# A change to a kernel

A Trainium2 kernel in Tile. Each change is traced through the code before it is run; then its result is given, and at the end why.

## The inputs

From the reference program:

~~~python
D_MODEL = 2048
BATCH = 1
SEQ = 256
DEPTH = 1
DEC_BATCH = 8
DEC_SEQ = 4
PAST_LEN = 2048
PAGE_SIZE = 128
HEAD_DIM = 128
HEADS_PER_GROUP = 4
GROUPS = ((128, 1), (512, 4), (2048, 16))
N_GROUPS = 3
N_ATT_HEADS = N_GROUPS * HEADS_PER_GROUP
ATT_WIDTH = N_ATT_HEADS * HEAD_DIM
ATT_OUT = HEADS_PER_GROUP * HEAD_DIM
BAND = 128
ATT_SCALE = HEAD_DIM ** -0.5
Q_BLOCK = 128
D_CONV = D_MODEL
CONV_W = 3
D_FF = 5632
LN_EPS = 1e-5
ALPHA = (2.0 * DEPTH) ** 0.25
BETA = (8.0 * DEPTH) ** -0.25
kernel_name = 'hybrid_shortconv_dilated_swa_convffn_step'
_drawn_inputs = setup_inputs
def setup_inputs(seed: int = 0) -> dict:
    key = jax.random.key(seed)
    ks = jax.random.split(key, 24)
    f32 = jnp.float32
    def nrm(k, shape, scale):
        return jax.random.normal(k, shape, f32) * scale
    col_scale = jnp.concatenate([jnp.full((sz,), sc, f32) for sz, sc in
                                 zip(_proj_sizes(), (BETA, 1.0, 1.0, 1.0, 1.0, BETA, 1.0, 1.0))])
    w_in = nrm(ks[0], (D_MODEL, sum(_proj_sizes())), D_MODEL ** -0.5) * col_scale
    kv_shape = lambda win: (DEC_BATCH, min(win, PAST_LEN), 2, HEADS_PER_GROUP, HEAD_DIM)
    return {
        'x_prompt': nrm(ks[1], (BATCH, SEQ, D_MODEL), 1.0),
        'x_sample': nrm(ks[2], (DEC_BATCH, DEC_SEQ, D_MODEL), 1.0),
        'state_conv_mix': nrm(ks[3], (DEC_BATCH, CONV_W - 1, D_CONV), 1.0),
        'cache_kv0': nrm(ks[4], kv_shape(GROUPS[0][0]), 1.0),
        'cache_kv1': nrm(ks[5], kv_shape(GROUPS[1][0]), 1.0),
        'cache_kv2': nrm(ks[6], kv_shape(GROUPS[2][0]), 1.0),
        'state_conv_ffn': nrm(ks[7], (DEC_BATCH, CONV_W - 1, D_FF), 1.0),
        'w_in': w_in,
        'w_conv_mix': nrm(ks[8], (CONV_W, D_CONV), CONV_W ** -0.5),
        'w_branch_a': nrm(ks[9], (D_CONV, D_MODEL), BETA * D_CONV ** -0.5),
        'w_branch_b': nrm(ks[10], (ATT_OUT, D_MODEL), BETA * ATT_OUT ** -0.5),
        'w_out': nrm(ks[11], (D_MODEL, D_MODEL), BETA * D_MODEL ** -0.5),
        'ln1_g': 1.0 + nrm(ks[12], (D_MODEL,), 0.02),
        'ln1_b': nrm(ks[13], (D_MODEL,), 0.02),
        'w_up': nrm(ks[14], (D_MODEL, 2 * D_FF), BETA * D_MODEL ** -0.5),
        'w_conv_ffn': nrm(ks[15], (CONV_W, D_FF), CONV_W ** -0.5),
        'w_down': nrm(ks[16], (D_FF, D_MODEL), BETA * D_FF ** -0.5),
        'ln2_g': 1.0 + nrm(ks[17], (D_MODEL,), 0.02),
        'ln2_b': nrm(ks[18], (D_MODEL,), 0.02),
    }
def setup_inputs(seed=0):
    import zlib
    import numpy as np
    out = dict(_drawn_inputs(seed))
    spreads = {}
    factors = {'ln1_g': 7.991, 'ln1_b': 7.592, 'ln2_g': 8.015, 'ln2_b': 8.047}
    for name, (base, spread) in spreads.items():
        noise = np.random.default_rng([zlib.crc32(name.encode()), seed]).standard_normal(out[name].shape)
        drawn = base * np.exp(spread * noise) if base else spread * noise
        out[name] = __import__('jax').numpy.asarray(drawn.astype(out[name].dtype))
    for name, factor in factors.items():
        out[name] = (out[name] * factor).astype(out[name].dtype)
    return out
~~~

## The kernel

This version passes the check below. Parts that the changes do not touch are left out, as marked.

~~~python
import math
from contextlib import ExitStack
import numpy as np
import concourse.bass as bass
import concourse.tile as tile
from concourse import mybir
from concourse._compat import with_exitstack
F32 = mybir.dt.float32
F32R = mybir.dt.float32r
AF = mybir.ActivationFunctionType
ALU = mybir.AluOpType
AX = mybir.AxisListType
PSUM = bass.MemoryType.PSUM
P = 128
D = 2048
KD = D // P
SEQ = 256
NB, NT = 8, 4
NS = NB * NT
T = SEQ + NS
H = T // 2
HG = H + 1
HX = 2 * HG + 2
FF = 5632
KF = FF // P
HK = KD // 2
THIRDS = (16, 16, 12)
NG, NH = 3, 4
DIL = (1, 4, 16)
BAND = 128
SCALE = P**-0.5
EPS = 1e-5
ALPHA = 2.0**0.25
UW = SEQ + 2 + NB * (NT + 2)
YW = UW - 2
BIG = 1e30
SW = NG * P + NG * NS
NC = 4
NI = SEQ // NC
NW = P // NC
NQ = P // 32
MB = 1 + 2 + 2
SLOPE = [[float(np.float32(2.0 ** (-8.0 * (g * NH + j + 1) / (NG * NH)))) for j in range(NH)] for g in range(NG)]
C_ID = 0
C_SB = C_ID + P
C_BM = C_SB + SW
C_TM = C_BM + NB * NS
C_M0 = C_TM + NT
C_M1 = C_M0 + NG * P
C_W = C_M1 + NG * 2 * P
R_WCM = 0
R_WCF = R_WCM + KD * 3
R_LN = R_WCF + KF * 3
R_SM = R_LN + 4 * KD
R_SF = R_SM + KD * 2 * NB
R_W = R_SF + KF * 2 * NB
NB_QKV = 3 * NG * NH
N_CT = 18
N_REST = 48
N_PIECE = 2
N_WARM = 17
PACE = 12, 13
LATER = 3
N_MOVES = 7
SUM_R = 0, 1, 2, 3
SUM_ALL = 4, 5, 6, 7, 12, 13, 14, 15
PLAIN = range(8, 12)
OUT_ORDER = (0, 2), (2, 2), (4, 2), (8, 2), (6, 2), (10, 2), (12, 2), (14, 2)
N_FILL = 3, 14
MEAN_HI, MEAN_LO, DEV_HI, DEV_LO = range(0, P, 32)
@with_exitstack
def layer_kernel(ctx: ExitStack, tc: tile.TileContext, ins, outs):
    nc = tc.nc
    pe, dve, act, pool, sp = nc.tensor, nc.vector, nc.scalar, nc.gpsimd, nc.sync
    big = ctx.enter_context(tc.tile_pool(name="big", bufs=1))
    wp = ctx.enter_context(tc.tile_pool(name="wp", bufs=3))
    wk = ctx.enter_context(tc.tile_pool(name="wk", bufs=2))
    ps = ctx.enter_context(tc.tile_pool(name="ps", bufs=5, space=PSUM))
    uid = [0]
    def nm(s):
        uid[0] += 1
        return f"{s}_{uid[0]}"
    def sb(pl, shape, tag, dt=F32, bufs=None):
        return pl.tile(shape, dt, tag=tag, name=nm(tag), bufs=bufs)
    def acc(half=H):
        return sb(ps, [P, half, 2], "acc")
    def h2(ap):
        return ap.rearrange("p (h a) -> p h a", h=2)
    def h3(ap):
        return ap.rearrange("p k (h a) -> p k h a", h=2)
    def t2(ap):
        return ap.rearrange("p (a h) -> p h a", h=2)
    def att(cols=512):
        return sb(ps, [P, cols], "att", bufs=2)
    def f32(ap):
        return ap.bitcast(F32)
    loads = [0]
    w_load = [None]
    steps_on = [False]
    no_sync = mybir.DependencyInfo(mybir.DependencyClass.NoSync, mybir.DependencyReason.DATA)
    def behind(i, after):
        tc.add_manual_dep(i.ins, after.ins.name, no_sync, reason="pace")
    copies = [(outs["o_rest"][n], ins["rest"][n]) for n in range(N_REST)]
    copies += [(outs["o_" + c][n], ins[c][n]) for n in range(N_CT) for c in ("ck", "cv")]
    def copy_rest(after):
        if copies:
            behind(sp.dma_start(*copies.pop()), after)
    w_split = []
    def half_block(st, k0, n):
        hi = sb(wp, [P, HK, P], "whi", F32R, bufs=4)
        lo = sb(wp, [P, HK, P], "wlo", F32R, bufs=4)
        w_split[:] = split(hi[:, :n, :], lo[:, :n, :], st[:, k0 : k0 + n, :])
        return hi, lo, n
    def weight_list():
        for b in range(3, NB_QKV + 3 * KD):
            yield ins["w_in"][b], KD
        for gate, w, nk in ((0, "w_a", KD), (KD, "w_b", NH)):
            for i in range(KD):
                yield ins["w_in"][NB_QKV + 3 * KD + gate + i], KD
                yield ins[w][i], nk
        for i in range(KD):
            yield ins["w_out"][i], KD
        f = wd = 0
        for nf in THIRDS:
            for _ in range(2 * nf):
                yield ins["w_up"][f], KD
                f += 1
            for _ in range(KD):
                yield ins["w_down"][wd : wd + nf * P * P].rearrange("(p c) -> p c", p=P), nf
                wd += nf * P * P
    w_left = weight_list()
    def prepare():
        src, nk = next(w_left, (None, 0))
        if nk == 0:
            return
        st = sb(wp, [P, KD, P], "wst")
        src = src.rearrange("p (k c) -> p k c", c=P)
        loads[0] += 1
        for k0 in range(0, nk, HK if loads[0] == 1 else nk):
            k = slice(k0, k0 + (HK if loads[0] == 1 else nk))
            d = sp.dma_start(st[:, k, :], src[:, k])
        n = loads[0]
        w_load[0] = d
        if n >= 20 and n % 10 in (0, 3, 7):
            copy_rest(d)
        w_ready.append([half_block(st, k0, min(HK, nk - k0)) for k0 in range(0, nk, HK)])
    last_mm = [None]
    prompt = [None, 0]
    soon, some_time = [], []
    def some_moves(n):
        for _ in range(n):
            for todo in (soon, some_time):
                if todo:
                    todo.pop(0)()
                    break
    def prompt_step():
        some_moves(N_MOVES)
        if prompt[0]:
            prompt[1] -= 1
            if prompt[1] <= 0:
                prompt[1] = next(prompt[0], None)
                if prompt[1] is None:
                    prompt[0] = None
    def product(x):
        w = w_ready.pop(0)
        if not w_ready:
            prepare()
        if steps_on[0]:
            next(steps, None)
        o = acc(x[0].shape[-1])
        mms(o, w, x)
        prompt_step()
        return o.rearrange("p a h -> p h a")
    def mms(out, w, x):
        nk = sum(n for _, _, n in w)
        k = 0
        for hi, lo, n in w:
            for c in range(n):
                xh_k, xl_k = (t[:, k].rearrange("p h a -> p a h") for t in x)
                pe.matmul(out, hi[:, c, :], xh_k, start=k == 0, stop=False)
                pe.matmul(out, hi[:, c, :], xl_k, start=False, stop=False)
                last_mm[0] = pe.matmul(out, lo[:, c, :], xh_k, start=False, stop=k == nk - 1)
                k += 1
    def split(hi, lo, src):
        return act.copy(hi, src), dve.tensor_tensor(lo, src, f32(hi), ALU.subtract)
    ones_d = sb(big, [P, P], "ones_d", F32R)
    ones_p = sb(big, [P, P], "ones_p", F32R)
    pool.memset(f32(ones_d), 1.0 / D)
    pool.memset(f32(ones_p), 1.0 / P)
    zero = sb(wk, [P, T], "cy", F32R, bufs=2)
    dve.memset(f32(zero), 0.0)
    o = sb(ps, [P, T], "acc")
    for _ in range(N_WARM):
        pe.matmul(o, zero[:, :P], zero, start=True, stop=True)
    xh = sb(big, [P, KD, HX], "xh", F32R)[:, :, : 2 * HG].rearrange("p k (h a) -> p k h a", h=2)
    xl = sb(big, [P, KD, HX], "xl", F32R)[:, :, : 2 * HG].rearrange("p k (h a) -> p k h a", h=2)
    x_in = ins["x"].rearrange("p (k t) -> p k t", t=T)
    xs = sb(big, [P, KD, T], "yah")
    w_ready = []
    w_two = sb(big, [P, 2, KD, P], "dd")
    w_two_hi = sb(big, [P, 2, KD, P], "yal", F32R)
    w_two_lo = [sb(wk, [P, 2, HK, P], "cache", F32R, bufs=3) for _ in range(2)]
    w_in_two = ins["w_in"][0:2].rearrange("b p (k c) -> p b k c", c=P)
    w_one = sb(wp, [P, KD, P], "wst")
    w_one_hi, w_one_lo = ([sb(wp, [P, HK, P], n, F32R, bufs=4) for _ in range(2)] for n in ("whi", "wlo"))
    w_in_one = ins["w_in"][2].rearrange("p (k c) -> p k c", c=P)
    for k0 in range(0, KD, N_PIECE):
        k = slice(k0, k0 + N_PIECE)
        if k0 == N_PIECE:
            i_table = act.copy(sb(wk, [P, 2], "wgb", bufs=2), f32(zero[:, :2]))
        i_x = (act if k0 <= N_PIECE else sp).dma_start(xs[:, k], x_in[:, k])
        if k0 == N_PIECE:
            behind(i_x, i_table)
        sp.dma_start(w_two[:, :, k], w_in_two[:, :, k])
        sp.dma_start(w_one[:, k], w_in_one[:, k])
    casts, rests = [], []
    for k0 in range(0, KD, N_PIECE):
        k = slice(k0, k0 + N_PIECE)
        h = slice(k0 % HK, k0 % HK + N_PIECE)
        parts = (
            (xh[:, k, :, :H], xl[:, k, :, :H], xs[:, k].rearrange("p k (a h) -> p k h a", h=2)),
            (w_two_hi[:, :, k], w_two_lo[k0 // HK][:, :, h], w_two[:, :, k]),
            (w_one_hi[k0 // HK][:, h], w_one_lo[k0 // HK][:, h], w_one[:, k]),
        )
        for n, (hi, lo, src) in enumerate(parts):
            if k0 or n == 2:
                casts.append(act.copy(hi, src))
            else:
                for c in range(N_PIECE):
                    e = (slice(None),) * (1 + n) + (slice(c, c + 1),)
                    if n == 0:
                        casts.append(act.copy(hi[e], src[e]))
                    else:
                        rests.append(dve.tensor_copy(hi[e], src[e]))
        rests += [dve.tensor_tensor(lo, src, f32(hi), ALU.subtract) for hi, lo, src in parts]
    for row in (casts, rests):
        for before, i in zip(row, row[1:]):
# ... lines 238 to 240 left out
    def first_three():
        prepare()
        o = [acc() for _ in range(3)]
        def first_w(lo, b, k):
            if b < 2:
                return w_two_lo[k // HK][:, b, k % HK] if lo else w_two_hi[:, b, k]
            return (w_one_lo if lo else w_one_hi)[k // HK][:, k % HK]
        before = None
        for k0 in range(0, KD, N_PIECE):
            for term in range(3):
                for blocks in ((0, 1), (2,)):
                    for k in range(k0, k0 + N_PIECE):
                        xk = x[term == 1][:, k].rearrange("p h a -> p a h")
                        for b in blocks:
                            i = pe.matmul(
                                o[b], first_w(term == 2, b, k), xk,
                                start=k == 0 and term == 0, stop=k == KD - 1 and term == 2,
                            )
                            if before is not None:
                                behind(i, before)
                            before = i
# ... lines 262 to 266 left out
    def pa_take(n):
        pa_at[0] += n
        return pa[:, pa_at[0] - n : pa_at[0]]
# ... lines 270 to 308 left out
    def in_a_row(row):
        for before, i in zip(row, row[1:]):
            behind(i, before)
    def turned(out, src, n_in=P, n_out=P):
        for b in range(0, n_in, 32):
            for a in range(0, n_out, 32):
                behind(dve.transpose(out[b : b + 32, :, a : a + 32], src[a : a + 32, :, b : b + 32]), w_split[1])
            yield
    def to_features(j):
        squares(o_squares, o_two)
        for c in range(NC):
            to = oT.rearrange("p (a h i c) -> p a c h i", a=2, h=2, c=NC // 2)[:, c % 2, c // 2]
            for d in range(0, P, 32):
                move(some_time, (c * 32, d), to[d : d + 32], o_squares[c * 32 : (c + 1) * 32, :, d : d + 32], True)
        some_time.append(lambda: split(h2(ybh[:, j])[:, :, :P], h2(ybl[:, j])[:, :, :P], h2(oT)))
    o_next = []
    def output_row():
        j, v, sums = o_next.pop()
        po = sb(ps, [P, SEQ], "acc")
        row = []
        for h in range(2):
            for b in range(2 + h):
                for c in range(NC):
                    at = slice(c * NW, (c + 1) * NW)
                    row.append(pe.matmul(
                        po[at, h * P : (h + 1) * P], sT[:, 2 * h + b, at], v[:, b if b <= h else 2 + c],
                        start=b == 0, stop=b == 1 + h,
                    ))
# ... lines 337 to 340 left out
    def squares(out, src):
        behind(dve.transpose(out, src), w_split[1])
    def move(todo, quadrants, out, src, on_dve=False):
        if len(set(quadrants)) == 1:
            pool.tensor_copy(out, src)
        elif on_dve:
            todo.append(lambda: behind(dve.tensor_copy(out, src), w_split[1]))
        else:
            todo.append(lambda: behind(act.copy(out, src), w_split[0]))
    def moved(out, src):
        for a in range(0, P, 32):
            for b in range(0, P, 32):
                move(soon, (a, b), out[b : b + 32, :, a : a + 32], src[a : a + 32, :, b : b + 32])
    def prompt_attention(j, q, kT, vT):
        k_class = kT[:, :, :SEQ].rearrange("p g (i c) -> p g c i", c=NC)
        s3 = [att((2 + h) * P) for h in range(2)]
        row = [last_mm[0]]
        for h in range(2):
            near = (1 + h) * P
            for g in range(NG):
                for c in range(NC):
                    at = slice(c * NW, (c + 1) * NW)
                    keys, k = (slice(near + (g - 1) * NI, near + g * NI), k_class[:, g, c]) if g else (
                        slice(0, near), kT[:, 0, :near])
                    row.append(pe.matmul(
                        s3[h][at, keys], q[:, g, h * P + c * NW : h * P + (c + 1) * NW], k, start=True, stop=True
                    ))
        if o_next:
# ... lines 369 to 373 left out
        for h in range(2):
            near = (1 + h) * P
            for g in range(NG):
                at = slice(near + (g - 1) * NI, near + g * NI) if g else slice(0, near)
                dve.scalar_tensor_tensor(
                    s[h][:, at], m_far[:, h, g - 1] if g else m_near[h], -SLOPE[g][j] / SCALE, s3[h][:, at],
                    ALU.mult, ALU.add,
                )
# ... lines 382 to 413 left out
    def far_tile(tile, w, sums, b):
        n = NH // 2
        rows = slice(b * NT, (b + 1) * NT)
        for h in range(2):
            j = slice(h * n, (h + 1) * n)
            t = tile[:, h * n_half : (h + 1) * n_half]
            yield t, t, w[:, j, rows], sums[:, j, :, rows].rearrange("p j q t -> p j t q")
    def near_tile(tile, w, sums, t, b0):
        n = NB // 4
        for h in range(2):
            b = slice(b0 + h * n, b0 + (h + 1) * n)
            yield (
                halves[h], tile[:, h * n_half : (h + 1) * n_half],
                w.rearrange("p j (b t) -> p t b j", t=NT)[:, t, b],
                sums.rearrange("p j q (b t) -> p t b j q", t=NT)[:, t, b],
            )
    def weighted(part, on_act):
        out, t, w, _ = part
        n = w.shape[1], w.shape[2], P
        o, t = (a.rearrange("p (a b c) -> p a b c", a=n[0], b=n[1]) for a in (out, t))
        if on_act:
            for a in range(n[0]):
                for b in range(n[1]):
                    behind(act.activation(o[:, a, b], t[:, a, b], AF.Copy, scale=w[:, a, b : b + 1]), w_split[0])
            return
        behind(pool.tensor_tensor(o, t, w.unsqueeze(3).broadcast_to([P, *n]), ALU.mult), w_split[1])
    def folded(part):
        t, _, _, out = part
        behind(dve.tensor_reduce(
            out, t.rearrange("p (a b q c) -> p a b q c", a=out.shape[1], b=out.shape[2], c=32), AX.X, ALU.add,
            apply_transpose=True,
        ), w_split[1])
    def sample_steps():
# ... lines 447 to 459 left out
        def by_row(t):
            return t.rearrange("p (j r) -> p j r", j=NH)
        def four_parts(out, sums, **flags):
            return [
                pe.matmul(by_row(out[q * 32 : (q + 1) * 32]), sel, sums[:, :, q], **flags) for q in range(NQ)
            ]
        ps_s = []
        def key_sums():
            pk = att(NG * P)
            row = []
            for g in range(NG):
                row += four_parts(pk[:, g * P : (g + 1) * P], sums_k[g], start=True, stop=True)
            ps_s.append(att(NG * NS))
            row += [
                pe.matmul(
                    ps_s[0][j * NS : (j + 1) * NS, k * NS : (k + 1) * NS], q_s[:, k, j, :],
                    k_s[:, k, j, :], start=True, stop=True,
                )
                for k in range(NG) for j in range(NH)
# ... lines 479 to 481 left out
        def by_fours(blocks):
            todo = blocks()
            return lambda: next(todo, None)
        def scores_by_row():
            yield from turned(*(t[:, : NG * P].rearrange("p (g k) -> p g k", g=NG) for t in (s, by_key)))
        def scores():
            dve.tensor_tensor(s[:, : NG * P], s[:, : NG * P], sbias[:, : NG * P], ALU.add)
            dve.tensor_tensor(s[:, NG * P :], ps_s[0], sbias[:, NG * P :], ALU.add)
            st = sb(wk, [P, 4], "st", bufs=4)
            dve.reduce_max(st[:, 0:1], s, AX.X)
            dve.tensor_scalar_mul(st[:, 1:2], st[:, 0:1], -SCALE)
            act.activation(s, s, AF.Exp, bias=st[:, 1:2], scale=SCALE, accum_out=st[:, 2:3])
            dve.reciprocal(st[:, 3:4], st[:, 2:3])
            dve.tensor_scalar_mul(s, s, st[:, 3:4])
        def weights_by_key():
            blocks = sw[1][:, : (NG + 1) * P].rearrange("p (g k) -> p g k", k=P)
            for b in range(0, P, 32):
                n = NG + (b < NG * NS)
                yield from turned(s_key[b : b + 32, :n], blocks[:, :n, b : b + 32], 32)
        def new_values():
            yield from turned(vn, v_s.rearrange("p j g r -> p j (g r)"), NG * NS)
        def output_by_feature():
            yield from turned(oT.unsqueeze(1), o_sb.unsqueeze(1))
        def new_output():
            p = att(P)
            in_a_row([last_mm[0]] + [
                pe.matmul(p[j * NS : (j + 1) * NS], sTn[:, j * NS : (j + 1) * NS], vn[:, j, :], start=True, stop=True)
                for j in range(NH)
            ])
            act.copy(o_sb, p)
        def output():
            po = att(P)
            row = [last_mm[0]]
            for g in range(NG):
                row += four_parts(po, sums_v[g], start=g == 0, stop=g == NG - 1)
            in_a_row(row)
            dve.tensor_tensor(oT, oT, po, ALU.add)
            split(*(h3(t)[:, :, :, P:] for t in (ybh, ybl)), oT.rearrange("p (j a h) -> p j h a", j=NH, h=2))
        for i, o in enumerate(range(0, P, 32)):
            if i == 1:
                dve.tensor_tensor(sel, ident[:, :32], ident[:, 32:64], ALU.add)
# ... lines 523 to 525 left out
        def at(n, what, *args):
            todo.setdefault(n, []).append((what, args))
        tiles = {}
        def load(which, n):
            tiles[which, n] = t = sb(wk, [P, 2048], "cache", bufs=3)
            behind(sp.dma_start(t, ins[which][n]), w_load[0])
        parts = {}
        def multiply(u, h, which, n, t):
            w, sums = (q_s, sums_k) if which == "ck" else (sT.rearrange("p g (j r) -> p g j r", j=NH), sums_v)
            if h:
                pass
            elif n < 2:
                parts[u] = list(near_tile(tiles[which, n], w[:, 0], sums[0], t, n * NB // 2))
            else:
                g, b = 1 + (n - 2) // NB, (n - 2) % NB
                parts[u] = list(far_tile(tiles[which, n], w[:, g], sums[g], b))
            weighted(parts[u][h], h == 1)
        def fold(u, h):
            folded(parts[u][h])
        near = [(n, t) for n in range(2) for t in range(NT)]
        far = [(n, 0) for n in range(2, N_CT)]
        u = 0
        now = LATER
        for which, order in (("ck", far + near), ("cv", near + far)):
            for i, (n, t) in enumerate(order):
                for h in range(2):
                    when = now + (2 * i + h) * PACE[0] // PACE[1]
# ... lines 553 to 576 left out
    for j in range(NH):
        for g in range(NG):
            q = (q_first.pop(0) if q_first else product(x)).rearrange("p h a -> p (a h)")
            act.copy(
                q_all[:, j, g].rearrange("p (h c i) -> p h c i", h=2, c=NC),
# ... lines 582 to 586 left out
            elif j == 1:
                for dst, src in ((prm, ins["prm"]),) if g else ((cst, ins["cst"][:, :C_BM]),):
                    behind(sp.dma_start(dst, src), w_load[0])
            steps_on[0] = j * NG + g >= NH * NG - 1 - LATER
# ... lines 591 to 601 left out
    def conv_in(u, state):
        pool.memset(u[:, 0:2], 0.0)
        tail = u[:, SEQ + 2 :].rearrange("p (b r) -> p b r", b=NB)
        pool.tensor_copy(tail[:, :, 0:2], prm[:, state : state + 2 * NB].rearrange("p (b r) -> p b r", b=NB))
        return u[:, 2 : SEQ + 2], tail[:, :, 2:]
    def conv(u, w0):
        y = sb(wk, [P, YW], "cy", bufs=2)
        act.activation(y, u[:, :YW], AF.Copy, scale=prm[:, w0 : w0 + 1])
        for i in (1, 2):
            dve.scalar_tensor_tensor(y, u[:, i : i + YW], prm[:, w0 + i : w0 + i + 1], y, ALU.mult, ALU.add)
        return y
    def of_tokens(p, s):
        return t2(p), s.rearrange("p b (r h) -> p h b r", h=2)
    def of_halves(t):
        return t[:, :, :P], t[:, :, P:].rearrange("p h (b r) -> p h b r", b=NB)
    def last_rows(dst, u):
        pool.tensor_copy(dst[:, 0:2], u[:, SEQ : SEQ + 2])
        return pool.tensor_copy(
            dst[:, 2:].rearrange("p (b r) -> p b r", b=NB),
            u[:, SEQ + 2 :].rearrange("p (b r) -> p b r", b=NB)[:, :, NT:],
        )
    def gated(out, y, o, add=None):
        yt = y[:, SEQ : SEQ + NB * (NT + 2)].rearrange("p (b r) -> p b r", b=NB)
        for a, b, c in zip(of_halves(h2(out)), of_tokens(y[:, :SEQ], yt[:, :, 2:]), of_halves(o)):
            if add is None:
                dve.tensor_tensor(a, b, c, ALU.mult)
            elif len(a.shape) == 3:
                dve.scalar_tensor_tensor(a, c, add, b, ALU.add, ALU.mult)
            else:
                for h in range(2):
                    dve.scalar_tensor_tensor(a[:, h], c[:, h], add, b[:, h], ALU.add, ALU.mult)
    cm = sb(big, [P, KD, 2 + 2 * NB], "cm")
    for i in range(KD):
        ph = product(x)
        h = sb(wk, [P, T], "h", bufs=2)
        act.copy(h2(h), ph)
        pc = product(x)
        u = sb(wk, [P, UW + 2], "u", bufs=2)
        up, us = conv_in(u[:, :UW], R_SM + i * 2 * NB)
        for a, b, c in zip(of_tokens(up, us), of_halves(h2(h)), of_halves(pc)):
            dve.tensor_tensor(a, b, c, ALU.mult)
        last_rows(cm[:, i], u[:, :UW])
        y = conv(u, R_WCM + i * 3)
        pb = product(x)
        if i == 0:
            yah, yal = (sb(big, [P, KD, T], n, F32R) for n in ("yah", "yal"))
        ya = sb(wk, [P, T], "ya", bufs=2)
        gated(ya, y, pb)
        split(yah[:, i], yal[:, i], ya)
    sp.dma_start(outs["o_cm"].rearrange("p (k r) -> p k r", k=KD), cm)
    ma = dd_all.rearrange("p (k t) -> p k t", t=T)
    for i in range(KD):
        pg = product(x)
        sg = sb(wk, [P, T], "h", bufs=2)
        act.activation(h2(sg), pg, AF.Sigmoid)
        o = product((h3(yah), h3(yal)))
        dve.tensor_tensor(h2(ma[:, i]), h2(sg), o, ALU.mult)
    for _ in steps:
        pass
    steps_on[0] = False
    mxh = sb(big, [P, KD, T], "yah", F32R)
    mxl = sb(big, [P, KD, T], "yal", F32R)
    for i in range(KD):
        pg = product(x)
        sg = sb(wk, [P, T], "h", bufs=2)
        act.activation(h2(sg), pg, AF.Sigmoid)
        o = product((h3(ybh), h3(ybl)))
        m = sb(wk, [P, T], "ya", bufs=2)
        dve.tensor_tensor(h2(m), h2(sg), o, ALU.mult)
        pool.tensor_tensor(m, m, ma[:, i], ALU.add)
        split(mxh[:, i], mxl[:, i], m)
    dd = sb(big, [P, KD, T], "dd")
    lw = sb(wk, [P, 7, T], "cache", bufs=3)
    class Norm:
        def __init__(self, g, b, tail):
            self.g, self.b, self.tail = g, b, tail
            self.s1, self.s2, self.c = (lw[:, k] for k in range(3))
        def first(self, d):
            hi = sb(wk, [P, T], "ya", F32R, bufs=2)
            act.copy(hi, d)
            p = att(T)
            pe.matmul(p, ones_p, hi, start=True, stop=True)
            act.copy(h2(self.c) if self.tail else self.c, t2(p) if self.tail else p)
            dve.tensor_tensor(d, d, p, ALU.subtract)
        def add(self, i, d):
            last = i == KD - 1
            q = self.s2 if i == 0 else sb(wk, [P, T], "cy", bufs=2)
            act.activation(q, d, AF.Square)
            i_sum = None
            if i == 0:
                i_sum = pool.tensor_copy(self.s1, d)
            elif not last or not self.tail:
                pool.tensor_tensor(self.s1, self.s1, d, ALU.add)
                i_sum = pool.tensor_tensor(self.s2, self.s2, q, ALU.add)
            if i == KD - 2:
                act.activation(lw[:, 3, 0:1], q[:, 0:1], AF.Abs_reciprocal_sqrt)
            if i == KD - 1 - self.tail:
                self.w = w = sb(big, [P, 4, T], "ybl", F32R)
                split(w[:, 0:2], w[:, 2:4], lw[:, 0:2])
            if last:
                p = self.p1, self.p2 = att(T), att(T)
                row = [last_mm[0]]
                for k in range(4):
                    row.append(
                        pe.matmul(p[k % 2], ones_d, self.w[:, k], start=k < 2, stop=k >= 2 and not self.tail)
                    )
                if self.tail:
                    row += [pe.matmul(o, f32(ones_d), e, start=False, stop=True) for o, e in zip(p, (d, q))]
                in_a_row(row)
                last_mm[0] = row[-1]
            return i_sum
        def at(self, c, i):
            return prm[:, c + i : c + i + 1]
        def finish(self):
            mu, v, r, t = (lw[:, k] for k in range(3, 7))
            act.copy(mu, self.p1)
            act.activation(t, self.p1, AF.Square)
            dve.scalar_tensor_tensor(v, self.p2, EPS, t, ALU.add, ALU.subtract)
            act.activation(r, v, AF.Abs_reciprocal_sqrt)
            dve.tensor_tensor(t, r, r, ALU.mult)
            dve.scalar_tensor_tensor(t, t, -0.5, v, ALU.mult, ALU.mult)
            dve.scalar_tensor_tensor(r, t, 1.5, r, ALU.add, ALU.mult)
            dve.scalar_tensor_tensor(mu, mu, -1.0, r, ALU.mult, ALU.mult)
            self.r, self.nmr = r, mu
        def factors(self, w):
            g, b = (prm[:, c : c + KD] for c in (self.g, self.b))
            n = KD // 4
            for i in range(0, KD, n):
                k = slice(i, i + n)
                f = sb(wk, [P, n, P], "sw", F32R, bufs=1)
                pool.memset(f32(f), 0.0)
                act.activation(f[:, :, MEAN_HI], g[:, k], AF.Copy, scale=-1.0)
                act.activation(f[:, :, MEAN_LO], g[:, k], AF.Copy, scale=-1.0)
                dve.scalar_tensor_tensor(
                    f[:, :, MEAN_HI + 1], g[:, k], -1.0, f32(f[:, :, MEAN_HI]), ALU.mult, ALU.subtract
                )
                act.copy(f[:, :, DEV_HI], b[:, k])
                act.copy(f[:, :, DEV_LO], b[:, k])
                dve.tensor_tensor(f[:, :, DEV_HI + 1], b[:, k], f32(f[:, :, DEV_HI]), ALU.subtract)
                yield
                p = att(n * P).rearrange("p (k c) -> p k c", k=n)
                for _ in turned(p, f32(f)):
                    pass
                yield
                act.copy(w[:, k], p)
        def prepare(self, i, d, hi, lo):
            return act.activation(hi, d, AF.Copy, scale=self.at(self.g, i)), dve.scalar_tensor_tensor(
                lo, d, self.at(self.g, i), f32(hi), ALU.mult, ALU.subtract
            )
        def finish_out(self, dh, dl, d_plain, w, rows, d_last, g_last, y, out):
            mu, t, r = (lw[:, k] for k in range(2, 5))
            mean, v = self.p1, self.p2
            r0 = sb(ps, [P, T], "acc")
            in_act = [act.activation(t, mean, AF.Square), act.copy(mu, mean)]
            def lower(at, src):
                return dve.tensor_tensor(rows[at : at + 32], src[at : at + 32], f32(rows[at : at + 32]), ALU.subtract)
            in_act.append(act.copy(rows[: MEAN_LO + 32], mean[: MEAN_LO + 32]))
            in_dve = [dve.scalar_tensor_tensor(v, v, EPS, t, ALU.add, ALU.subtract)]
            in_dve.append(lower(MEAN_LO, mean))
            in_act.append(act.activation(r0, v, AF.Abs_reciprocal_sqrt))
            in_act.append(act.activation(t, r0, AF.Square))
            in_dve.append(dve.scalar_tensor_tensor(t, t, -0.5, v, ALU.mult, ALU.mult))
            in_dve.append(dve.scalar_tensor_tensor(r, t, 1.5, r0, ALU.add, ALU.mult))
            in_pe = [last_mm[0]]
            idle = sb(ps, [P, T], "long", bufs=1)
            def fill(n):
                in_pe.extend(pe.matmul(idle, ident_r, dh[:, 0], start=True, stop=True) for _ in range(n))
            def parts(i):
                o = sb(ps, [P, T], "acc")
                if i == KD - 1:
                    in_pe.append(pe.matmul(o, g_last, d_last, start=True, stop=False))
                else:
                    in_pe.append(pe.matmul(o, ident_r, dh[:, i], start=True, stop=False))
                    in_pe.append(pe.matmul(o, ident_r, dl[:, i], start=False, stop=False))
                return o
            def product_r(i, o):
                in_dve.append(dve.tensor_tensor(y[:, i], o, r, ALU.mult))
            early = [(i, parts(i)) for i in SUM_R]
            fill(N_FILL[0])
            in_pe += [pe.matmul(o, w[:, i], rows, start=False, stop=True) for i, o in early]
            fill(N_FILL[1])
            dev = mean
            in_dve.append(dve.tensor_tensor(dev, v, r, ALU.mult))
            in_act.append(act.copy(rows[DEV_HI:], dev[DEV_HI:]))
            for n, (i, o) in enumerate(early):
                if n == 2:
                    in_dve.append(lower(DEV_LO, dev))
                product_r(i, o)
            late = []
            for n, i in enumerate(SUM_ALL):
                late.append((i, parts(i)))
                if n >= 3:
                    i, o = late[n - 3]
                    in_pe.append(pe.matmul(o, w[:, i], rows, start=False, stop=True))
                    product_r(i, o)
            for i, o in late[-3:]:
                in_pe.append(pe.matmul(o, w[:, i], rows, start=False, stop=True))
                product_r(i, o)
            in_pool = []
            for b, op in ((mu, ALU.subtract), (r, ALU.mult)):
                for k0 in range(0, len(PLAIN), 2):
                    k = d_plain[:, k0 : k0 + 2]
                    in_pool.append(pool.tensor_tensor(k, k, b.unsqueeze(1).broadcast_to([P, 2, T]), op))
            for k0, n in OUT_ORDER:
                for i in range(k0, k0 + n):
                    if i in SUM_R:
                        in_act.append(act.activation(y[:, i], y[:, i], AF.Identity, bias=self.at(self.b, i)))
                    elif i in PLAIN:
                        in_act.append(act.activation(
                            y[:, i], d_plain[:, i - PLAIN[0]], AF.Identity, bias=self.at(self.b, i),
                            scale=self.at(self.g, i),
                        ))
                sp.dma_start(out[:, k0 : k0 + n, :], y[:, k0 : k0 + n, :])
            for row in (in_act, in_dve, in_pool, in_pe):
                in_a_row(row)
    n1 = Norm(R_LN, R_LN + KD, False)
    for i in range(KD):
        o = product((h3(mxh), h3(mxl)))
        xf = sb(wk, [P, T], "h", bufs=2)
        pool.tensor_tensor(h2(xf), f32(x[0][:, i]), f32(x[1][:, i]), ALU.add)
        if i == 0:
            dve.scalar_tensor_tensor(h2(dd[:, i]), h2(xf), ALPHA, o, ALU.mult, ALU.add)
            n1.first(dd[:, i])
            for c in range(2):
                split(xh[:, :, c, H], xl[:, :, c, H], prm[:, R_LN + c * KD : R_LN + (c + 1) * KD])
        else:
            dve.scalar_tensor_tensor(xf, xf, ALPHA, n1.c, ALU.mult, ALU.subtract)
            dve.tensor_tensor(h2(dd[:, i]), h2(xf), o, ALU.add)
        act.activation(x[0][:, i], h2(dd[:, i]), AF.Copy, scale=n1.at(n1.g, i))
        dve.scalar_tensor_tensor(
            x[1][:, i], h2(dd[:, i]), n1.at(n1.g, i), f32(x[0][:, i]), ALU.mult, ALU.subtract
        )
        n1.add(i, dd[:, i])
    n1.finish()
    def normed(o):
        w = sb(wk, [P, 2], "wgb", bufs=2)
        act.copy(w, o[:, :, H])
        t = sb(wk, [P, T], "h", bufs=2)
        dve.tensor_tensor(h2(t), o[:, :, :H], h2(n1.r), ALU.mult)
        dve.scalar_tensor_tensor(t, n1.nmr, w[:, 0:1], t, ALU.mult, ALU.add)
        return h2(t), w[:, 1:2]
    cf = sb(big, [P, KF, 2 + 2 * NB], "qk_s")
    f = 0
    n2 = Norm(R_LN + 2 * KD, R_LN + 3 * KD, True)
    n2_w = sb(wk, [P, KD, P], "cache", F32R, bufs=3)
    factors = n2.factors(n2_w)
    ident_r = sb(big, [P, P], "v_s", F32R)
    act.copy(ident_r, ident)
    sums = []
    for part, nf in enumerate(THIRDS):
        gh = sb(big, [P, KD, T], "yah", F32R)
        gl = sb(big, [P, KD, T], "yal", F32R)
        for k in range(nf):
            pa = product(x_gb if part == 0 else x)
            u = sb(wk, [P, UW + 2], "u", bufs=2)
            up, us = conv_in(u[:, :UW], R_SF + f * 2 * NB)
            if part == 0:
                pa, b1 = normed(pa)
                for a, b in zip(of_tokens(up, us), of_halves(pa)):
                    act.activation(a, b, AF.Identity, bias=b1)
            else:
                for a, b in zip(of_tokens(up, us), of_halves(pa)):
                    act.copy(a, b)
            i_rows = last_rows(cf[:, f], u[:, :UW])
            y = conv(u, R_WCF + f * 3)
            act.activation(y, y, AF.Silu)
            pb = product(x_gb if part == 0 else x)
            gf = sb(wk, [P, T], "ya", bufs=2)
            if part == 0:
                gated(gf, y, *normed(pb))
            else:
                gated(gf, y, pb)
            last_split = split(gh[:, k], gl[:, k], gf)
            f += 1
            if part == 1:
                next(factors, None)
            if part == 0:
                with tc.issue_after(i_rows.ins):
                    pool.tensor_tensor(dd[:, k], dd[:, k], n1.r, ALU.mult)
                    pool.tensor_tensor(dd[:, k], dd[:, k], n1.nmr, ALU.add)
                act.activation(dd[:, k], dd[:, k], AF.Identity, bias=n1.at(n1.b, k), scale=n1.at(n1.g, k))
        if f == KF:
            sp.dma_start(outs["o_cf"].rearrange("p (k r) -> p k r", k=KF), cf)
        if f == KF:
            dh, dl = (sb(big, [P, KD, T], n, F32R) for n in ("xh", "xl"))
            n2_rows = sb(big, [P, T], "ybh", F32R)
            pool.memset(f32(n2_rows[DEV_HI:]), 0.0)
            g_last = sb(wk, [P, P], "ya", bufs=2)
            act.activation(g_last, ident, AF.Copy, scale=n2.at(n2.g, KD - 1))
            d_plain = sb(wk, [P, len(PLAIN), T], "sw", bufs=1)
        for i in range(KD):
            o = product((h3(gh), h3(gl)))
            if part == 0:
                for i_x, *before in zip(split(x[0][:, i], x[1][:, i], h2(dd[:, i])), last_split, w_split):
                    for b in before:
                        behind(i_x, b)
                dve.scalar_tensor_tensor(h2(dd[:, i]), h2(dd[:, i]), ALPHA, o, ALU.mult, ALU.add)
            elif f < KF:
                dve.tensor_tensor(h2(dd[:, i]), h2(dd[:, i]), o, ALU.add)
            else:
                if i > 0:
                    i_c = pool.tensor_tensor(dd[:, i], dd[:, i], n2.c, ALU.subtract)
                    if i > 2:
                        behind(i_c, sums[i - 3])
                by_sum = i not in PLAIN
                d = sb(wk, [P, T], "h", bufs=2) if by_sum else d_plain[:, i - PLAIN[0]]
                dve.tensor_tensor(
                    d.rearrange("p (a h) -> p a h", h=2), dd[:, i].rearrange("p (h a) -> p a h", h=2),
                    o.rearrange("p h a -> p a h"), ALU.add,
                )
                if i == 0:
                    n2.first(d)
                sums.append(n2.add(i, d))
                if by_sum and i < KD - 1:
                    n2.prepare(i, d, dh[:, i], dl[:, i])
    yf = sb(big, [P, KD, T], "yah")
    y_out = outs["o_y"].rearrange("p (k t) -> p k t", k=KD)
    n2.finish_out(dh, dl, d_plain, n2_w, n2_rows, d, g_last, yf, y_out)
def _constants():
    c = np.zeros((P, C_W), np.float32)
    c[:, C_ID : C_ID + P] = np.eye(P)
    for g in range(NG):
        for qb, base in ((0, C_M0), (1, C_M1)):
            nk = P * (qb + 1)
            dist = qb * P + np.arange(P)[:, None] - np.arange(nk)[None, :]
            ok = (dist >= 0) & (dist % DIL[g] == 0) & (dist <= BAND * DIL[g])
            c[:, base + g * nk : base + (g + 1) * nk] = np.where(ok, dist, BIG)
    slopes = np.array(SLOPE, np.float64)
    row = np.arange(P)
    rj, rb, rt = row // NS, row % NS // NT, row % NT
    for g in range(NG):
        i = np.arange(P)
        if g == 0:
            dist = P + rt[:, None] - i[None, :]
            ok = dist <= BAND
        else:
            dist = np.broadcast_to(DIL[g] * (P - i)[None, :], (P, P))
            ok = np.ones((P, P), bool)
        v = -slopes[g][rj][:, None] * dist / SCALE
        c[:, C_SB + g * P : C_SB + (g + 1) * P] = np.where(ok, v, -BIG)
        kb, kt = np.arange(NS) // NT, np.arange(NS) % NT
        dist = rt[:, None] - kt[None, :]
        ok = (rb[:, None] == kb[None, :]) & ((dist >= 0) if g == 0 else (dist == 0))
        v = -slopes[g][rj][:, None] * dist * DIL[g] / SCALE
        c[:, C_SB + NG * P + g * NS : C_SB + NG * P + (g + 1) * NS] = np.where(ok, v, -BIG)
    bm = (np.arange(NB)[:, None] == (np.arange(NS) // NT)[None, :]).astype(np.float32)
    c[:, C_BM : C_BM + NB * NS] = bm.reshape(1, -1)
    c[:, C_TM : C_TM + NT] = rt[:, None] == np.arange(NT)[None, :]
    return c
def _blocks(w, order=None):
    k, n = w.shape
    b = w.reshape(k // P, P, n // P, P).transpose(2, 1, 0, 3)
    if order is not None:
        b = b[order]
    return np.ascontiguousarray(b).reshape(-1, P, k)
def _by_feature(a, k):
    a = a.reshape(-1, k, P)
    return a.transpose(2, 1, 0).reshape(P, -1)
def _shapes():
    return {
        "o_y": (P, KD * T),
        "o_k": (NH, P, NG * T),
        "o_v": (NH, P, NG * T),
        "o_cm": (P, KD * (2 + 2 * NB)),
        "o_cf": (P, KF * (2 + 2 * NB)),
        "o_ck": (N_CT, P, 2048),
        "o_cv": (N_CT, P, 2048),
        "o_rest": (N_REST, P, 2048),
    }
# ... lines 971 to 1023 left out
def _collect(r):
    y = r["o_y"].reshape(P, KD, T).transpose(2, 1, 0).reshape(T, D)
    def rows(o, k):
        o = o.reshape(P, k, 2 + 2 * NB).transpose(2, 1, 0).reshape(2 + 2 * NB, k * P)
        return o[:2].reshape(1, 2, k * P), o[2:].reshape(NB, 2, k * P)
    cm_p, cm_s = rows(r["o_cm"], KD)
    cf_p, cf_s = rows(r["o_cf"], KF)
    kv = np.stack([r[n].reshape(NH, P, NG, T).transpose(2, 3, 0, 1) for n in ("o_k", "o_v")], axis=2)
    new = kv[:, SEQ:].reshape(NG, NB, NT, 2, NH, P)
# ... lines 1033 to 1040 left out
    def old(n):
        k = ck[n : n + NB].reshape(NB, P, NH, 4, P).transpose(0, 4, 3, 2, 1)
        v = cv[n : n + NB].reshape(NB, P, NH, 4, P).transpose(0, 1, 3, 2, 4)
        return np.stack([k, v], axis=3)
# ... lines 1045 to 1047 left out
    )
    kv_s = [np.concatenate([o[:, NT:], new[g]], axis=1) for g, o in enumerate((old0, old1, old2))]
    return (
        y[:SEQ].reshape(1, SEQ, D),
# ... lines 1052 to 1063 left out
def kernel(**inputs):
    import concourse.bacc as bacc
    from concourse.bass_utils import run_bass_kernel_spmd
    nc = bacc.Bacc("TRN2", target_bir_lowering=False, num_devices=1)
    arrays, ins, outs = {}, {}, {}
    for name, a in _lay_out(inputs).items():
        a = np.ascontiguousarray(a)
        arrays[f"in_{name}"] = a
        ins[name] = nc.dram_tensor(f"in_{name}", a.shape, F32, kind="ExternalInput").ap()
    for name, shape in _shapes().items():
        outs[name] = nc.dram_tensor(f"out_{name}", shape, F32, kind="ExternalOutput").ap()
    with tile.TileContext(nc, schedule_with_timeline_sim=True) as tc:
        layer_kernel(tc, ins, outs)
    r = run_bass_kernel_spmd(nc, [arrays], core_ids=[0]).results[0]
# ... lines 1078 to 1080 left out
~~~

## The check

Each version is built for the chip and then run in the instruction-level simulator with its race detector on. The run must end, and the outputs must be finite and agree with the reference within bounds. A version can fail by a data race, a semaphore race, a deadlock, NaN or inf, wrong values, a read of memory that it has not written, or a refusal by the build. The simulator fills memory that was never written with NaN and refuses most reads of bytes that still belong to an earlier tile. Tile gives a tile its slot at its first write; tiles of one tag take their slots in the order in which the code first writes them, while other ready work may be reordered; a deadlock over slots is found when the kernel is built. The race detector takes semaphore waits and drains, with what follows from them, as order. Queue order serves between TensorE's matmuls and transposes, except in the row-tile case below; on another engine it does not order a compute instruction's write after an earlier compute instruction's read, whatever the distance. It also counts as data races, when nothing orders them, two engines on one PSUM bank and 32-partition quadrant, reads included; two matmuls from different row tiles of one tiling mode into one bank and quadrant; and two Pool instructions in which different Q7 cores both read or both write the same 16 partitions, the cores being counted from each operand's start partition. A wait on an engine's compute instruction covers its earlier compute instructions. Most reads of SBUF or PSUM bytes last written under another tensor's name are refused, padding included.

## Change 1, to the kernel above

~~~diff
--- before.py
+++ after.py
@@ -63,10 +63,11 @@
 LATER = 3
 N_MOVES = 7
 SUM_R = 0, 1, 2, 3
-SUM_ALL = 4, 5, 6, 7, 12, 13, 14, 15
+SUM_ALL = 15, 4, 5, 6, 7, 12, 13, 14
+AHEAD = 5
 PLAIN = range(8, 12)
-OUT_ORDER = (0, 2), (2, 2), (4, 2), (8, 2), (6, 2), (10, 2), (12, 2), (14, 2)
-N_FILL = 3, 14
+OUT_ORDER = (0, 2), (2, 2), (4, 2), (8, 2), (6, 2), (15, 1), (10, 2), (12, 2), (14, 1)
+N_FILL = 3, 4
 MEAN_HI, MEAN_LO, DEV_HI, DEV_LO = range(0, P, 32)
 @with_exitstack
 def layer_kernel(ctx: ExitStack, tc: tile.TileContext, ins, outs):
@@ -766,8 +767,8 @@
             idle = sb(ps, [P, T], "long", bufs=1)
             def fill(n):
                 in_pe.extend(pe.matmul(idle, ident_r, dh[:, 0], start=True, stop=True) for _ in range(n))
-            def parts(i):
-                o = sb(ps, [P, T], "acc")
+            def parts(i, o=None):
+                o = sb(ps, [P, T], "acc") if o is None else o
                 if i == KD - 1:
                     in_pe.append(pe.matmul(o, g_last, d_last, start=True, stop=False))
                 else:
@@ -779,24 +780,27 @@
             early = [(i, parts(i)) for i in SUM_R]
             fill(N_FILL[0])
             in_pe += [pe.matmul(o, w[:, i], rows, start=False, stop=True) for i, o in early]
-            fill(N_FILL[1])
-            dev = mean
+            dev = lw[:, 5]
             in_dve.append(dve.tensor_tensor(dev, v, r, ALU.mult))
             in_act.append(act.copy(rows[DEV_HI:], dev[DEV_HI:]))
             for n, (i, o) in enumerate(early):
                 if n == 2:
                     in_dve.append(lower(DEV_LO, dev))
                 product_r(i, o)
-            late = []
-            for n, i in enumerate(SUM_ALL):
-                late.append((i, parts(i)))
-                if n >= 3:
-                    i, o = late[n - 3]
-                    in_pe.append(pe.matmul(o, w[:, i], rows, start=False, stop=True))
-                    product_r(i, o)
-            for i, o in late[-3:]:
+            def complete(i, o):
                 in_pe.append(pe.matmul(o, w[:, i], rows, start=False, stop=True))
                 product_r(i, o)
+            late = [(SUM_ALL[0], parts(SUM_ALL[0], att(T)))]
+            fill(N_FILL[1])
+            late.append((SUM_ALL[1], parts(SUM_ALL[1], sb(ps, [P, T], "long", bufs=1))))
+            late.append((SUM_ALL[2], parts(SUM_ALL[2])))
+            late += [(i, parts(i)) for i in SUM_ALL[3:AHEAD]]
+            for o in late[: AHEAD - 1]:
+                complete(*o)
+            for n, i in enumerate(SUM_ALL[AHEAD:], AHEAD - 1):
+                late.append((i, parts(i)))
+                complete(*late[n])
+            complete(*late[-1])
             in_pool = []
             for b, op in ((mu, ALU.subtract), (r, ALU.mult)):
                 for k0 in range(0, len(PLAIN), 2):
~~~

### Trace

1. The diff, in order.
   - Constants: `SUM_ALL` starts with 15, `AHEAD = 5` is new, `OUT_ORDER` is split around 14 and 15, and `N_FILL` becomes 3, 4.
   - `parts(i, o=None)`: the caller may supply the PSUM tile.
   - `fill(N_FILL[1])` moves behind block 15's first matmul. `dev` moves from `mean` (PSUM, tag "att") to `lw[:, 5]` (SBUF, tag "cache").
   - The late loop is replaced by `complete` and a new order. Block 15 uses a third "att" tile, block 4 a second "long" tile, and blocks 5, 6, 7, 12, 13, 14 use "acc".

2. Do the lists still cover every block? `SUM_R` 0-3, `PLAIN` 8-11 and the new `SUM_ALL` {15, 4, 5, 6, 7, 12, 13, 14} make 16 distinct blocks. `OUT_ORDER` stores 0-1, 2-3, 4-5, 8-9, 6-7, 15, 10-11, 12-13, 14, each block once. The slice `y[:, 15:16, :]` is [128, 1, 288] on both sides. Every store is traced after the writes it reads: `product_r` for the sums, and the activations inside the loop for `SUM_R` and `PLAIN`. Coverage is complete.

3. Trips of the new loop.
   - `late[0]` = 15, `late[1]` = 4, `late[2]` = 5. Then `SUM_ALL[3:5]` adds 6 and 7, so the length is 5.
   - `late[: AHEAD - 1]` completes 15, 4, 5, 6.
   - `enumerate(SUM_ALL[5:], 4)`: n=4 appends 12 and completes `late[4]` = 7. n=5 appends 13 and completes `late[5]` = 12. n=6 appends 14 and completes `late[6]` = 13.
   - `complete(*late[-1])` completes 14.

   Eight started, eight completed, each with one `start=True` and one `stop=True`. In `for o in late[: AHEAD - 1]: complete(*o)` each tuple is (i, o), which matches the parameters.

4. PSUM space. The pool holds 5 "acc", 2 "att" and 1 "long" bank, 8 in all. [128, 288] fp32 is 1152 bytes, inside a 2 KiB bank. No tag gets another buffer, so the total stays at 8.

5. Can block 15's "att" tile get a slot? Both slots hold `p1` (`mean`) and `p2` (`v`). The accessors of `p1` are the sum matmuls, `act.activation(t, mean, AF.Square)`, `act.copy(mu, mean)`, `act.copy(rows[: MEAN_LO + 32], ...)` and `lower(MEAN_LO, mean)`. With `dev = lw[:, 5]` nothing touches `mean` later; under the old `dev = mean` the bank would have stayed live through `lower(DEV_LO, dev)`.
   - On PE the first matmul of 15 stands behind the four early `w[:, i], rows` matmuls, which already need `rows` from that copy and that `lower`.
   - Those two depend on no later PE work. In `in_dve`, `lower(MEAN_LO)` comes second, after `v`, which needs only `t` and `p2`.

   No cycle forms. Reuse waits for the release of `p1`, so PE does not write the bank while ACT or DVE reads it. `v` stays in `p2`'s other bank until `dev` is formed. The PSUM page of the Trainium skill makes two engines on one bank and quadrant an error, and the release covers that here.

6. The second "long" tile, one slot. `idle` is written only by `fill`. Both calls come before `parts(SUM_ALL[1], sb(... "long" ...))`, and there is no third call. All accessors of `idle` in view are PE matmuls over the full 128 rows, earlier in `in_pe`. The new group opens with `start=True`, so it overwrites what `idle` left. The same-bank PE writes are not in different row tiles, and queue order serves there. Would a late fill corrupt block 4? No fill is issued after its first matmul.

7. The "acc" ring of five: `r0`, early 0, 1, 2, 3.
   - Block 5 needs a free slot. `r0`'s last reader is `scalar_tensor_tensor(r, t, 1.5, r0, ...)`, which depends on no later matmul.
   - Block 6 needs early 0 released by `product_r(0)`, block 7 needs `product_r(1)`. Both follow `dev` in `in_dve`, and their stops are already ahead on PE.
   - Block 12 needs `product_r(2)`, which sits behind `lower(DEV_LO, dev)`. That waits on `act.copy(rows[DEV_HI:], ...)`, whose write must follow the early reads of `rows`, all earlier on PE.
   - Block 13 needs `product_r(3)`. Block 14 needs `product_r(5)`; 5 was completed before 12 was begun, and its DVE predecessors are the products of 15 and 4, both completed earlier on PE.

   The DVE order after early is 15, 4, 5, 6, 7, 12, 13, 14, the same as PE's completion order. Slots come free in time and the wait graph has no loop.

8. Is `lw[:, 5]` free and written before it is read? `lw` is [128, 7, 288]. The tail norm uses 0, 1, 2 (`s1`, `s2`, `c`), one column of 3 as scratch, then `mu, t, r` = 2, 3, 4. Index 5 was `n1.r`, from `range(3, 7)` in `finish`. Its readers are `normed` and the `dd` scaling, both only in `part == 0`. So its value is dead, and the write after those reads is a dependency of one tile that Tile tracks. The writer `dve.tensor_tensor(dev, v, r, ALU.mult)` precedes both readers in the code and fills all 128 partitions, under the same tile's name. `mu` and `r`, which Pool reads for `PLAIN`, are indices 2 and 4, disjoint from 5.

9. Operand legality. `dev = v * r` has one PSUM input and one SBUF input. `act.copy(rows[64:], dev[64:])` now reads SBUF, still fp32 in and float32r out. `lower(DEV_LO, dev)` now has two SBUF inputs, `dev[96:128]` and `rows[96:128]`. Does that meet the VectorE hazard for inputs in different quadrants? Both start at partition 96, so the condition for an A instruction in the Trainium skill's VectorE page is not met.

10. Are `rows` in the right state for each matmul? The early four blocks are traced before `rows[DEV_HI:]` is written, so they see its memset zeros and later get their bias from ACT's `bias=self.at(self.b, i)`. All late `complete` calls are traced after `lower(DEV_LO, dev)` and see the full rows. Block 15 opens early with `g_last, d_last`, which does not read `rows`; its `rows` matmul comes only in `complete`. The value of `dev` is the same fp32 product in either memory.

11. Operands of the moved block 15. `g_last` is written before the last product loop and `d_last` is the `d` of i = 15, in tag "h". Neither "ya" nor "h" is allocated again. `w[:, 15]` comes from `factors`: four chunks with two yields each end by the ninth `next`, and part 1 makes 16. The operands are ready.

12. Has removing ten fills taken away a needed wait? A fill reads only `ident_r` and `dh[:, 0]` and writes `idle`, which nobody reads. The order on `rows`, the "acc" tiles and `r` comes from their own data and slot dependencies. The removed matmuls took only time with them.

13. Weighing: coverage, slot order, index 5, quadrants and accumulation flags all close. The left-out lines bear on none of these places except any earlier "att" or "long" users, whose code is finished by then. The riskiest new access is the PE write of block 15 into `p1`'s former bank; the release of `p1` closes it, and `dev = lw[:, 5]` makes `lower(MEAN_LO, mean)` the last use of `mean`, ahead of that write. The forecast is that the version passes.

Verdict before the run: it passes the check (chance of passing: 91 in 100).

### Result

The version passed the check. It also gave the right result on a Trainium2 chip.

## Why change 1 passed

A near version read memory that it had not written, or went out of bounds:

~~~text
RuntimeError: Attempt to read data for sbuf tensor yah_2247_20345 (id: 1925) accessed memory that's potentially conflicting with
  - yah_1591_14578 (line 85, id: 1364)
~~~

From that version to this one:

~~~diff
--- before.py
+++ after.py
@@ -67,6 +67,6 @@
 AHEAD = 5
 PLAIN = range(8, 12)
-OUT_ORDER = (0, 2), (2, 2), (4, 2), (8, 2), (6, 2), (10, 2), (12, 2), (14, 2)
-N_FILL = 3, 4, 4
+OUT_ORDER = (0, 2), (2, 2), (4, 2), (8, 2), (6, 2), (15, 1), (10, 2), (12, 2), (14, 1)
+N_FILL = 3, 4
 MEAN_HI, MEAN_LO, DEV_HI, DEV_LO = range(0, P, 32)
 @with_exitstack
@@ -796,14 +796,10 @@
             late.append((SUM_ALL[2], parts(SUM_ALL[2])))
             late += [(i, parts(i)) for i in SUM_ALL[3:AHEAD]]
-            n_done = 2
-            for i, o in late[:n_done]:
-                complete(i, o)
-            for i in SUM_ALL[AHEAD:]:
-                for o in late[n_done : n_done + 2]:
-                    complete(*o)
-                n_done += 2
+            for o in late[: AHEAD - 1]:
+                complete(*o)
+            for n, i in enumerate(SUM_ALL[AHEAD:], AHEAD - 1):
                 late.append((i, parts(i)))
-            for o in late[n_done:]:
-                complete(*o)
+                complete(*late[n])
+            complete(*late[-1])
             in_pool = []
             for b, op in ((mu, ALU.subtract), (r, ALU.mult)):
~~~

The change could most easily have broken in the count of the new loop: every block begun by `parts` must also reach `complete`, because `product_r` there is the only writer of `y[:, i]` for the late blocks. With `AHEAD = 5`, `late[: AHEAD - 1]` completes 15, 4, 5, 6. The loop then appends 12, 13, 14 and completes `late[4]`, `late[5]`, `late[6]`, which are 7, 12, 13. `complete(*late[-1])` finishes 14.

The near version advanced `n_done` by 2 on each trip without looking at the list's length. It completed 15, 4; then 5, 6; then 7, 12; then `late[6:8]`, which held only 13 because 14 was appended afterwards. `n_done` was 8, so `late[n_done:]` was empty and `product_r` for 14 was never issued. The store `(14, 2)` read `y[:, 14]`. `yf` has tag "yah", so those bytes still belonged to an earlier "yah" tile, as the message says; that `yah_2247_20345` is `yf` follows from the code, since the message names only the tag.

The deciding rule, from the check and the message, is that the simulator refuses most reads of SBUF or PSUM bytes last written under another tensor's name, this store's among them. Changing `OUT_ORDER` to `(14, 1)` alone would still store the missing block (not run).

The trace in hindsight. The forecast was right. Step 3 decided it: its hand run shows eight blocks begun and eight completed, 14 by the last call, which is the count the near version missed. Step 13 ranks block 15's reuse of `p1`'s bank as riskiest; that is sound, and the result settles it together with the slot orders of steps 6 and 7.

Step 8, "Its readers are `normed` and the `dd` scaling": `finish` also reads `r`, index 5, three times, all earlier. Step 11, "Neither "ya" nor "h" is allocated again": after `g_last`, `n2.first` takes one more "ya" tile at i = 0; with `bufs=2` it gets the other slot. Neither slip alters the outcome. No step rested on left-out lines.

To carry over. When a software-pipelined loop of begun and completed blocks is rewritten, run its indices by hand to the last trip and check that the block appended last is also completed before the store that reads its output.
